# One transformer layer: latent attention, convolution and a mixture of experts

A Trainium2 kernel in Tile, and a series of changes to it. Each change is traced through the code, then its result is given.

The kernel normalises the embedded tokens, computes latent attention beside a gated 31-tap convolution, adds the output projection and residual, and then ranks tokens per expert for a mixture-of-experts block. Many fp32 operands are split into a rounded part `hi` and a remainder `lo`, and `mm3` adds three tensor-engine products in a PSUM bank, while the scalar, vector and gpsimd engines make the splits and do the elementwise work. Working memory includes a set of fixed slots of 8 KiB per partition reached through `slot(i)`, four rotating single-buffer tiles from `tmp()`, and PSUM banks whose counts `bank` fixes: three "pj", two "tr" and one each of "st", "cn" and "cv". Data dependencies on these tiles and slots order the engines, and `pin` additionally keeps program order on an engine while that engine is in `ordered`.

## The inputs

The reference program's inputs, by name, type and shape:

~~~text
x: float32 [1, 512, 1024]
positions: int32 [1, 512]
emb_ln_g: float32 [1024]
emb_ln_b: float32 [1024]
w_in: float32 [1, 1024, 1696]
q_norm_g: float32 [1, 384]
w_qb: float32 [1, 384, 768]
kv_norm_g: float32 [1, 256]
w_kvb: float32 [1, 256, 1024]
conv_w: float32 [1, 31, 512]
conv_b: float32 [1, 512]
conv_ln_g: float32 [1, 512]
conv_ln_b: float32 [1, 512]
w_o: float32 [1, 1024, 1024]
ln1_g: float32 [1, 1024]
ln1_b: float32 [1, 1024]
w_router: float32 [1, 1024, 16]
w_gate: float32 [1, 16, 1024, 2048]
w_up: float32 [1, 16, 1024, 2048]
w_down: float32 [1, 16, 2048, 1024]
ln2_g: float32 [1, 1024]
ln2_b: float32 [1, 1024]
~~~

## The kernel

This version passes the check below. Parts that the changes do not touch are left out, as marked.

~~~python
from contextlib import ExitStack, contextmanager
import concourse.bass as bass
import concourse.tile as tile
from concourse import mybir
from concourse._compat import with_exitstack
F32 = mybir.dt.float32
F32R = mybir.dt.float32r
BF16 = mybir.dt.bfloat16
I32 = mybir.dt.int32
AF = mybir.ActivationFunctionType
OP = mybir.AluOpType
AX = mybir.AxisListType
D, S, TT, DC = 1024, 512, 4, 8
HEADS, NOPE, ROPE, VD = 8, 64, 32, 64
QR, KVR, CC, CW = 384, 256, 512, 31
E, CAP, FF = 16, 64, 2048
ALPHA = 2.0 ** 0.25
LN_EPS, RMS_EPS = 1e-5, 1e-6
QK_SCALE = (NOPE + ROPE) ** -0.5
MAGIC = 12582912.0
INV_2PI = 0.15915494309189535
PI_LO = 3.1415925
PREFETCH, LATE = 22, 14
WIN_GROUPS = (("a01", 672, 256), ("g01", 1184, 256), ("q1", 256, 256), ("q2", 512, 160), ("q0", 0, 256),
              ("a23", 928, 256), ("g23", 1440, 256))
def two_pi_parts():
    import numpy as np
    rest, parts = 2 * np.pi, []
    for bits in (8, 8, 8):
        e = int(np.floor(np.log2(rest)))
        q = 2.0 ** (e - bits + 1)
        p = float(np.floor(rest / q) * q)
        parts.append(p)
        rest -= p
    parts.append(float(np.float32(rest)))
    return parts
@with_exitstack
def layer_kernel(ctx, tc, x, positions, emb_ln_g, emb_ln_b, w_in, q_norm_g, w_qb, kv_norm_g, w_kvb,
# ... lines 39 to 42 left out
    nc.alloc_sbuf_tensor("arena", [128, 20 * 2048], F32)
    slots = ctx.enter_context(tc.tile_pool(name="slots", bufs=1))
    keep = ctx.enter_context(tc.tile_pool(name="keep", bufs=1))
    low = [0]
    @contextmanager
    def filler(after=0):
        saved = tc.cur_priority
        low[0] = max(low[0], 100000 + after)
        tc.cur_priority = low[0]
        yield
        low[0] = tc.cur_priority
        tc.cur_priority = saved
    pairs = ((14, 8), (9, 11), (17, 6), (15, 16), (12, 13), (0, 1), (18, 7), (10, 2), (3, 4), (5, 19))
    place = {i: 2 * b + h for b, pair in enumerate(pairs) for h, i in enumerate(pair)}
    handles = {}
    def slot(i, dt=F32):
        if (i, dt) not in handles:
            handles[i, dt] = nc.alloc_sbuf_tensor_at(f"s{len(handles)}", [128, 2048], dt,
                                                     offset=base + place[i] * 8192)
        return handles[i, dt].ap()
    def big_tile(b):
        if b not in handles:
            handles[b] = nc.alloc_sbuf_tensor_at(f"b{b}", [128, 4096], F32, offset=base + b * 16384)
        return handles[b].ap()
    def quarters(t):
        return [t[:, j * 512:(j + 1) * 512] for j in range(4)]
    def bcast(v, n):
        return bass.AP(tensor=v.tensor, offset=v.offset, ap=[[0, 128], [1, n]])
    def rows(v, n):
        return bass.AP(tensor=v.tensor, offset=v.offset, ap=[[128, n], [1, 128]])
# ... lines 73 to 75 left out
    first_chunks = [i for i in first_chunks if i < LATE] + list(range(16, 16 + PREFETCH - LATE - 2))
    def take_big(back=True):
        b = ring.pop(0)
        if back:
            ring.append(b)
        return big_tile(b)
    def quarter_tile(q, dt=F32):
        return slots.tile([128, S], dt, name=f"q{q}")
    def pair_tile(dt=F32R):
        return slots.tile([128, 2, S], dt, name="sq", bufs=2)
    def source(i, n):
        e, r = divmod(i, 24)
        k, c = divmod(r, 8)
        if k < 2:
            rows = (w_gate, w_up)[k][0, e, c // 2 * 256:c // 2 * 256 + 256, :]
            v = rows.rearrange("(p a) n -> p a n", a=2)
            return v[:, c % 2:c % 2 + n, :]
        rows = w_down[0, e, c // 2 * 512:c // 2 * 512 + 512, :]
        v = rows.rearrange("(p a m) n -> p a (m n)", a=2, m=2)
        return v[:, c % 2:c % 2 + n, :]
# ... lines 96 to 129 left out
    ident = keep.tile([128, 128], F32, name="ident")
    nc.vector.tensor_scalar(ident, jp, 0.0, None, op0=OP.is_equal)
    before = keep.tile([128, 128], BF16, name="before")
    nc.vector.tensor_scalar(before, jp, 0.0, None, op0=OP.is_gt)
    halves = keep.tile([128, 128], F32, name="halves")
# ... lines 135 to 140 left out
    ag = keep.tile([128, TT, 2], F32, name="ag")
    nc.vector.tensor_copy(ag[:, :, 1], tok_i)
    second = keep.tile([128, 1], F32, name="second")
    nc.vector.tensor_scalar(second, ag[:, 0, 1:2], 64.0, None, op0=OP.is_ge)
    idx = keep.tile([128, 1], I32, name="idx")
    ones_b = keep.tile([128, 128], BF16, name="ones_b")
    nc.vector.memset(ones_b, 1.0)
    nc.gpsimd.iota(iota_i, pattern=[[1, CAP]], base=0, channel_multiplier=0)
    iota = keep.tile([128, CAP], F32, name="iota")
    nc.vector.tensor_copy(iota, iota_i)
    gb = keep.tile([128, 4 * DC], F32, name="gb")
    gbp = keep.tile([128, 2, DC], F32, name="gbp")
    half_n = keep.tile([128, 1], F32, name="half_n")
    nc.vector.memset(half_n, -0.5)
    h1 = keep.tile([128, TT, D], F32, name="h1")
    aff = keep.tile([128, TT, E], F32, name="aff")
    pos = keep.tile([128, TT, E], F32, name="pos")
    first_ring = [i for pair in pairs for i in pair]
    ring = list(range(len(pairs)))
    ordered = set()
    def pin(engine, ins):
        if engine in ordered:
            tc.keep_in_program_order(ins)
    def tensor(ins):
        pin(nc.tensor, ins)
    def vector(ins):
        pin(nc.vector, ins)
    def scalar(ins):
        pin(nc.scalar, ins)
    def rstd_of(mv):
        nc.gpsimd.tensor_scalar(mv[:, 2:3], mv[:, 1:2], LN_EPS, None, op0=OP.add)
        nc.gpsimd.tensor_tensor(mv[:, 2:3], mv[:, 2:3], half_n, op=OP.pow)
        vector(nc.vector.scalar_tensor_tensor(mv[:, 3:4], mv[:, 0:1], -1.0, mv[:, 2:3], op0=OP.mult, op1=OP.mult))
    def split(hi, lo, src, eng):
        scalar(nc.scalar.activation(hi, src, AF.Identity))
        pin(eng, eng.tensor_tensor(lo, src, hi.bitcast(F32), op=OP.subtract))
    lost = keep.tile([128, 2, TT, TT + 1], F32, name="lost")
    nc.vector.memset(lost, 0.0)
    nc.vector.tensor_scalar(lost[:, :, :, TT], ag[:, None, :, 1].to_broadcast([128, 2, TT]), 1.0 - S, None, op0=OP.add)
    def compare(e, t, here, mask):
        tensor(nc.tensor.transpose(here, aff[:, t, e:e + 1].to_broadcast([128, 128]), ident))
        for u in range(t + 1):
            vector(nc.vector.scalar_tensor_tensor(mask[:, u], here, aff[:, u, e:e + 1], ones_b if u < t else before,
                                                  op0=OP.is_le, op1=OP.mult, accum_out=lost[:, e % 2, u, t:t + 1]))
    def count(t, sums, mask):
        for u in range(t + 1):
            tensor(nc.tensor.matmul(sums[:, t:t + 1], mask[:, u], ones_b[:, :1], start=u == 0, stop=u == t))
    def rank(e, sums):
        both = keep.tile([128, TT], F32, name="both", bufs=2)
        nc.vector.reduce_sum(both, lost[:, e % 2], axis=AX.X)
        nc.vector.tensor_tensor(pos[:, :, e], sums, both, op=OP.subtract)
    def mask_tile(pool, bufs=4):
        return pool.tile([128, TT, 128], BF16, name="mask", bufs=bufs)
    def mm3(p, a, b, start, stop, **kw):
        tensor(nc.tensor.matmul(p, a[0], b[0], start=start, stop=False, **kw))
        tensor(nc.tensor.matmul(p, a[0], b[1], start=False, stop=False, **kw))
        tensor(nc.tensor.matmul(p, a[1], b[0], start=False, stop=stop, **kw))
    with ExitStack() as pre:
        tp = pre.enter_context(tc.tile_pool(name="pre", bufs=1))
        ps = pre.enter_context(tc.tile_pool(name="pre_ps", bufs=1, space=bass.MemoryType.PSUM))
        def bank(kind="pj"):
            return ps.tile([128, 512], F32, name=kind, bufs={"pj": 3, "tr": 2, "st": 1, "cn": 1, "cv": 1}[kind])
        n_tmp = [0]
        def tmp():
            n_tmp[0] += 1
            return quarter_tile(n_tmp[0] % 4)
        lat = quarters(slot(18))
        s19 = slot(19)
        G, V = nc.gpsimd, nc.vector
        xv = [h1[:, t, :] for t in range(TT)]
        for t in range(TT):
            nc.sync.dma_start(xv[t], x[0, t * 128:(t + 1) * 128, :])
        vrows = [tp.tile([n, 128], F32, name=f"vrow{i}") for i, n in enumerate((16, 17))]
        row_of = lambda r: (0, r) if r < 16 else (1, r - 16) if r < 33 else (2, r - 33)
        col = {}
        def load_rows(vectors):
            r0 = sum(n for n, _ in col.values())
            for name, v, n in vectors:
                i, r = row_of(r0)
                nc.scalar.dma_start(vrows[i][r:r + n, :], rows(v, n))
                col[name] = (n, r0)
                r0 += n
        raws = {}
        win_slots = [(6, 7), (8, 9), (10, 11), (12, 13)]
        def load_win(g):
            name, c0, n = WIN_GROUPS[g]
            raw = slot((14, 15, 0, 1, 14, 15, 14)[g])[:, :8 * n].rearrange("p (c n) -> p c n", c=8)
            src = w_in[0, :, c0:c0 + n].rearrange("(c p) n -> p c n", p=128)
            raws[g] = raw
            return [lambda a=a: nc.sync.dma_start(raw[:, 4 * a:4 * a + 4], src[:, 4 * a:4 * a + 4]) for a in range(2)]
        win = {}
        def split_win(g):
            name, c0, n = WIN_GROUPS[g]
            raw = raws.pop(g)
            hi, lo = (slot(i, F32R).rearrange("p (c n) -> p c n", c=8) for i in win_slots[g % 4])
            for j in range(2):
                win[c0 + 128 * j] = (hi, lo, 128 * j)
                for a in range(2):
                    cs, ns = slice(4 * a, 4 * a + 4), slice(128 * j, 128 * j + 128)
                    if name == "q2" and j:
                        for c in range(4 * a, 4 * a + 4):
                            kb = raw[:, c, None, 128:160].to_broadcast([128, 4, ROPE])
                            h4, l4 = (z[:, c, 128:].rearrange("p (r n) -> p r n", r=4) for z in (hi, lo))
                            nc.scalar.activation(h4, kb, AF.Identity)
                            pin(nc.gpsimd, nc.gpsimd.tensor_tensor(l4, kb, h4.bitcast(F32), op=OP.subtract))
                    else:
                        split(hi[:, cs, ns], lo[:, cs, ns], raw[:, cs, ns], nc.gpsimd)
                    yield
        l0, l1 = load_win(0), load_win(1)
        for ld in (l0[0], l1[0]):
            ld()
        load_rows((("eg", emb_ln_g, 8), ("eb", emb_ln_b, 8)))
        for ld in (l0[1], l1[1]):
            ld()
        small = quarter_tile(5)
        vcol, cw = small[:, :65], small[:, 72:72 + 4 * CW].rearrange("p (a b) -> p a b", a=4)
        wr2 = small[:, 200:200 + 2 * DC * E].rearrange("p (c a e) -> p c a e", c=DC, a=2)
        wr_b, rinv = small[:, 456:456 + E], small[:, 472:472 + TT * HEADS].rearrange("p (t h) -> p t h", t=TT)
        def to_columns(a, b):
            pv = bank("cn")
            nc.tensor.transpose(pv[:, :b - a], vrows[row_of(a)[0]], ident[:b - a, :b - a])
            nc.vector.tensor_copy(vcol[:, a:b], pv[:, :b - a])
        to_columns(0, 16)
        def vc(name, i):
            return vcol[:, col[name][1] + i:col[name][1] + i + 1]
        ones_f = tmp()[:, :128]
        nc.vector.memset(ones_f, 1.0)
        ones_r = tp.tile([128, 128], F32R, name="ones_r")
        nc.vector.tensor_copy(ones_r, ones_f)
        def run(*gens):
            for g in gens:
                for _ in g:
                    pass
        def idle(n, kind="pj"):
            p = bank(kind)
            for _ in range(n):
                tensor(nc.tensor.matmul(p[:, :128], ident, ident, start=True, stop=True))
        idle(30, "cv")
        hhi = quarters(slot(2, F32R)) + quarters(slot(3, F32R))
        hlo = quarters(slot(4, F32R)) + quarters(slot(5, F32R))
        hT = list(zip(hhi, hlo))
        sp0, sp1 = split_win(0), split_win(1)
        mve = [tp.tile([128, 4], F32, name="mve", bufs=4) for _ in range(TT)]
        def xhat(t):
            mv = mve[t]
            vector(nc.vector.scalar_tensor_tensor(mv[:, 3:4], mv[:, 0:1], -1.0, mv[:, 2:3], op0=OP.mult, op1=OP.mult))
            if t % 2:
                vector(nc.vector.tensor_scalar(xv[t], xv[t], mv[:, 2:3], mv[:, 3:4], op0=OP.mult, op1=OP.add))
            else:
                scalar(nc.scalar.activation(xv[t], xv[t], AF.Identity, scale=mv[:, 2:3], bias=mv[:, 3:4]))
        ordered.update((nc.vector, nc.gpsimd))
        for t in range(TT):
            st = tp.tile([128, 2, 6], F32, name="st", bufs=2)
            mv = mve[t]
            for a in range(2):
                vector(nc.vector.bn_stats(st[:, a, :], xv[t][:, a * 512:(a + 1) * 512]))
                if a == 0 and t > 1:
                    xhat(t - 2)
            vector(nc.vector.bn_aggr(mv[:, 0:2], st))
            pin(G, nc.gpsimd.tensor_scalar(mv[:, 2:3], mv[:, 1:2], LN_EPS, None, op0=OP.add))
            pin(G, nc.gpsimd.tensor_tensor(mv[:, 2:3], mv[:, 2:3], half_n, op=OP.pow))
        ordered.add(nc.scalar)
        xhat(2)
        xhat(3)
        next(sp0)
        for c in range(DC):
            p = bank("tr")
            for t in range(TT):
                nc.tensor.transpose(p[:, t * 128:(t + 1) * 128], xv[t][:, c * 128:(c + 1) * 128], ident)
            scalar(nc.scalar.activation(hhi[c], p, AF.Identity, scale=vc("eg", c), bias=vc("eb", c)))
            hf = tmp()
            vector(nc.vector.tensor_scalar(hf, p, vc("eg", c), vc("eb", c), op0=OP.mult, op1=OP.add))
            vector(nc.vector.tensor_tensor(hlo[c], hf, hhi[c].bitcast(F32), op=OP.subtract))
            next((sp1, sp0)[c % 2], None)
        run(sp0, sp1)
        ordered.clear()
        def project(c0, kind="pj"):
            p = bank(kind)
            hi, lo, j = win[c0]
            for c in range(DC):
                mm3(p, (hi[:, c, j:j + 128], lo[:, c, j:j + 128]), hT[c], c == 0, c == DC - 1)
            return p
        load_rows((("qg", q_norm_g, 3), ("kg", kv_norm_g, 2), ("cb", conv_b, 4), ("cg", conv_ln_g, 4),
                   ("cbb", conv_ln_b, 4)))
        cwrow = lat[2][:CW]
        nc.scalar.dma_start(cwrow, conv_w[0])
        rr = tp.tile([128, 2], F32, name="rr")
        nc.scalar.dma_start(rr, rope_rows)
        pos_i = lat[3].bitcast(I32)
        nc.scalar.dma_start(pos_i, bcast(positions, S))
        to_columns(16, 33)
        pw = bank("cn")
        for j in range(4):
            nc.tensor.transpose(pw[:, j * CW:(j + 1) * CW], cwrow[:, j * 128:(j + 1) * 128], ident[:CW, :CW])
        nc.vector.tensor_scalar(cw, pw[:, :4 * CW].rearrange("p (a b) -> p a b", a=4), 0.5, None, op0=OP.mult)
        HP = S + CW - 1
        hp = [s19[:, j * HP:(j + 1) * HP] if j < 3 else tp.tile([128, HP], F32, name="hp") for j in range(4)]
        cva = quarters(slot(16))
        for j in range(4):
            nc.gpsimd.memset(hp[j][:, 0:CW // 2], 0.0)
            nc.gpsimd.memset(hp[j][:, HP - CW // 2:HP], 0.0)
        def glu(j, n_act=0, sg=None):
            pa = project(QR + KVR + ROPE + j * 128)
            pg = project(QR + KVR + ROPE + CC + j * 128)
            sg = tmp() if sg is None else sg
            nc.scalar.activation(sg, pg, AF.Tanh, scale=0.5)
            nc.vector.scalar_tensor_tensor(hp[j][:, CW // 2:CW // 2 + S], sg, 1.0, pa, op0=OP.add, op1=OP.mult)
            src = [hp[j][:, k:k + S] for k in range(CW)]
            w = [cw[:, j, k:k + 1] for k in range(CW)]
            part = bank("cv")
            for k in range(n_act):
                if k:
                    pt = tmp()
                    nc.scalar.activation(pt, src[k], AF.Identity, scale=w[k])
                    nc.gpsimd.tensor_tensor(cva[j], cva[j], pt, op=OP.add)
                else:
                    nc.scalar.activation(cva[j], src[k], AF.Identity, scale=w[k], bias=vc("cb", j))
            with filler():
                for k in range(n_act, CW):
                    if k == 0:
                        nc.vector.tensor_scalar(part, src[k], w[k], vc("cb", j), op0=OP.mult, op1=OP.add)
                    else:
                        nc.vector.scalar_tensor_tensor(part if k < CW - 1 else cva[j], src[k], w[k],
                                                       cva[j] if k == n_act else part, op0=OP.mult, op1=OP.add)
        sinS, cosT = lat[2:]
        def rope_tables():
            posf = tmp()
            nc.vector.tensor_copy(posf, pos_i)
            ang = tmp()
            nc.vector.tensor_scalar(ang, posf, rr[:, 0:1], None, op0=OP.mult)
            kk = tmp()
            nc.vector.tensor_scalar(kk, ang, INV_2PI, MAGIC, op0=OP.mult, op1=OP.add)
            nc.vector.tensor_scalar(kk, kk, MAGIC, None, op0=OP.subtract)
            for part in two_pi_parts():
                nc.vector.scalar_tensor_tensor(ang, kk, -part, ang, op0=OP.mult, op1=OP.add)
            nc.vector.tensor_scalar(ang, ang, PI_LO, -PI_LO, op0=OP.min, op1=OP.max)
            nc.scalar.activation(sinS, ang, AF.Sin, scale=rr[:, 1:2])
            nc.scalar.activation(cosT, ang, AF.Sin, scale=0.5)
            nc.vector.tensor_tensor(cosT, cosT, cosT, op=OP.mult)
            nc.vector.tensor_scalar(cosT, cosT, -2.0, 1.0, op0=OP.mult, op1=OP.add)
        def squares(p, total=None):
            sf = tmp()
            nc.scalar.activation(sf, p, AF.Square)
            if total is not None:
                nc.gpsimd.tensor_tensor(sf, total, sf, op=OP.add)
            return sf
        def add_up(pst, total):
            sq = pair_tile()
            split(sq[:, 0], sq[:, 1], total, nc.gpsimd)
            for i in range(2):
                nc.tensor.matmul(pst, ones_r, sq[:, i], start=i == 0, stop=i == 1)
        def root(p, scale, eps, rs):
            m = tmp()
            nc.vector.tensor_tensor(m.rearrange("p (t n) -> p t n", t=TT), p.rearrange("p (t n) -> p t n", t=TT),
                                    ident[:, None, :].to_broadcast([128, TT, 128]), op=OP.mult)
            nc.vector.reduce_sum(rs, m.rearrange("p (t n) -> p t n", t=TT), axis=AX.X)
            nc.gpsimd.tensor_scalar(rs, rs, scale, eps, op0=OP.mult, op1=OP.add)
            nc.gpsimd.tensor_tensor(rs, rs, half_n.to_broadcast([128, TT]), op=OP.pow)
        def root_row(p, scale, eps):
            rs = tp.tile([128, TT], F32, name="rs", bufs=2)
            root(p, scale, eps, rs)
            r = bank("cn")
            for t in range(TT):
                nc.tensor.transpose(r[:, t * 128:(t + 1) * 128], rs[:, t:t + 1].to_broadcast([128, 128]), ident)
            return r
        shuf = [(i + 16) % 32 for i in range(32)]
        def rope(p, dst):
            raw = tmp()
            nc.scalar.activation(raw, p, AF.Identity)
            sh = tmp()
            nc.vector.stream_shuffle(sh, raw, shuf)
            nc.gpsimd.tensor_tensor(raw, raw, cosT, op=OP.mult)
            nc.vector.tensor_tensor(sh, sh, sinS, op=OP.mult)
            nc.vector.tensor_tensor(sh, raw, sh, op=OP.add)
            split(dst[0], dst[1], sh, nc.gpsimd)
        def load(g):
            for ld in load_win(g):
                ld()
        load(2)
        load(3)
        glu(0, 3)
        rope_tables()
        run(split_win(2))
        load(4)
        load(5)
        glu(1, 3)
        run(split_win(3))
        s0, s1, s17 = slot(0, F32R), slot(1, F32R), slot(17, F32R)
        cqn = list(zip(quarters(s0)[:3], quarters(s1)[:3]))
        ckvn = list(zip((quarters(s0)[3], quarters(s1)[3]), quarters(s17)[:2]))
        kraw = lat[:2]
        sq = None
        pst = bank("st")
        for j in range(2):
            p = project(QR + j * 128)
            nc.scalar.activation(kraw[j], p, AF.Identity)
            sq = squares(p, sq)
            run(split_win(4)) if j else None
        load(6)
        pk = project(QR + KVR)
        add_up(pst, sq)
        kpe = (quarters(s17)[3], quarter_tile(4, F32R))
        rope(pk, kpe)
        run(split_win(5))
        wq_raw = []
        def load_wq(b):
            t = slot(15 - b)[:, :1152].rearrange("p (c n) -> p c n", c=3)
            nc.sync.dma_start(t, w_qb[0, :, b * 384:(b + 1) * 384].rearrange("(c p) n -> p c n", p=128))
            wq_raw.append(t)
        load_wq(0)
        sq = None
        for j in range(3):
            p = project(j * 128)
            if j == 0:
                r = root_row(pst, 1.0 / KVR, RMS_EPS)
                for i, (hi, lo) in enumerate(ckvn):
                    nc.vector.scalar_tensor_tensor(kraw[i], kraw[i], vc("kg", i), r, op0=OP.mult, op1=OP.mult)
                    split(hi, lo, kraw[i], nc.gpsimd)
            nc.scalar.activation(cqn[j][0], p, AF.Identity, scale=vc("qg", j))
            nc.vector.scalar_tensor_tensor(cqn[j][1], p, vc("qg", j), cqn[j][0].bitcast(F32), op0=OP.mult, op1=OP.subtract)
# ... lines 461 to 466 left out
        rq = tp.tile([128, TT], F32, name="rq")
# ... lines 468 to 471 left out
        for b in range(2):
            w4 = wq_raw[b].rearrange("p c (h f) -> p c h f", h=4)
            for c in range(3):
# ... lines 475 to 478 left out
                split(hi, lo, w4[:, c, :, NOPE:], nc.gpsimd)
        wkvb = slot(15).rearrange("p (c n) -> p c n", c=2)
        nc.sync.dma_start(wkvb, w_kvb[0].rearrange("(c p) n -> p c n", p=128))
        s6, s7 = quarters(slot(6, F32R)), quarters(slot(7, F32R))
        wkn, wv = list(zip(s6[:2], s6[2:])), list(zip(s7[:2], s7[2:]))
        for w, o in ((wkn, 0), (wv, NOPE)):
            for c in range(2):
                hi, lo = (z.rearrange("p (h f) -> p h f", h=HEADS) for z in w[c])
                split(hi, lo, wkvb[:, c, :].rearrange("p (h f) -> p h f", h=HEADS)[:, :, o:o + 64], nc.gpsimd)
        qr = {}
        def rotary(g):
            p = bank("cn")
            for c in range(3):
                w = tuple(wqr[c][:, k * 256 + g * 128:k * 256 + (g + 1) * 128] for k in range(2))
                mm3(p, w, cqn[c], c == 0, c == 2)
            qr[g] = pair_tile()
            rope(p, (qr[g][:, 0], qr[g][:, 1]))
        rotary(0)
        rotary(1)
        glu(3, 4, kraw[0])
        qk = []
        for r in range(2):
            e, o = (quarters(slot(4 - 2 * r + s, F32R)) for s in range(2))
            qk.append((e[0:2], e[2:4], o[0:2], o[2:4]))
        zero = tp.tile([128, 1], F32, name="zero")
        nc.vector.memset(zero, 0.0)
        def copy_to(k, dst, src, r0):
            if k:
                nc.gpsimd.tensor_tensor(dst, src, zero[r0:r0 + dst.shape[0]].to_broadcast(dst.shape), op=OP.add)
            else:
                nc.scalar.activation(dst, src, AF.Identity)
        def same_rows(qe, ke, qo, ko):
            for k in range(2):
                copy_to(k, ke[k][64:96], kpe[k][64:96].bitcast(F32), 64)
                copy_to(k, ko[k][0:64], kpe[k][0:64].bitcast(F32), 0)
                copy_to(0, qo[k][0:32], zero[:32].to_broadcast([32, S]), 0)
        same_rows(*qk[0])
        def heads(i, w, n, src, even, odd, kind):
            p = bank(kind)
            for c in range(n):
                mm3(p, tuple(z[:, i * 128:(i + 1) * 128] for z in w[c]), src[c], c == 0, c == n - 1)
            split(even[0][0:64], even[1][0:64], p[0:64], nc.vector)
            split(odd[0][64:128], odd[1][64:128], p[64:128], nc.vector)
        def keys(i, kind="cn"):
            qe, ke, qo, ko = qk[i % 2]
            heads(i, wkn, 2, ckvn, ke, ko, kind)
        def queries(i, kind="cn"):
            qe, ke, qo, ko = qk[i % 2]
            heads(i, wqn, 3, cqn, qe, qo, kind)
            for n, dst in ((2 * (i % 2), [z[64:96] for z in qe]), (2 * (i % 2) + 1, [z[32:64] for z in qo])):
                for k in range(2):
                    copy_to(k, dst[k], qr[i // 2][32 * n:32 * n + 32, k, :].bitcast(F32), 32 * n)
        keys(0, "tr")
        queries(0, "tr")
        vt = quarters(slot(14))
        for i in range(4):
            p = bank()
            for c in range(2):
                mm3(p, tuple(z[:, i * 128:(i + 1) * 128] for z in ckvn[c]), wv[c], c == 0, c == 1)
            nc.scalar.activation(vt[i], p, AF.Identity)
        same_rows(*qk[1])
        wo, raw_wo = {}, {}
        def load_wo(half, q, r):
            t = slot(r)
            if half == 0:
                nc.sync.dma_start(t.rearrange("p (c n) -> p c n", c=2),
                                  w_o[0, q * 256:q * 256 + 256, :].rearrange("(c p) n -> p c n", p=128))
            else:
                nc.sync.dma_start(t.rearrange("p (c n) -> p c n", c=4),
                                  w_o[0, 512:, q * 512:q * 512 + 512].rearrange("(c p) n -> p c n", p=128))
            return t.rearrange("p (c n) -> p c n", c=2)
        def split_wo(half, q, raw, pair, engines):
            hi, lo = (slot(i, F32R).rearrange("p (c n) -> p c n", c=2) for i in pair)
            for a in range(2):
                for c in range(2):
                    cs = slice(a * 512, (a + 1) * 512)
                    split(hi[:, c, cs], lo[:, c, cs], raw[:, c, cs], engines[2 * c + a])
                    i = (2 * q + c, a) if half == 0 else (4 + 2 * c + a, q)
                    wo[i] = tuple(z[:, c, cs] for z in (hi, lo))
                    yield
        def pieces(n):
            for i in range(n):
                next(wo_split[i % 2], None)
        vrows.append(tp.tile([32, 128], F32, name="vrow0"))
        load_rows((("g1", ln1_g, 8), ("b1", ln1_b, 8), ("g2", ln2_g, 8), ("b2", ln2_b, 8)))
        to_columns(33, 65)
        nc.vector.tensor_copy(gb, vcol[:, 33:65])
        vrowp = tmp()[:DC, :256]
        for a, v in enumerate((ln1_g, ln1_b)):
            nc.scalar.dma_start(vrowp[4 * a:4 * a + 4, :],
                                bass.AP(tensor=v.tensor, offset=v.offset, ap=[[256, 4], [1, 256]]))
        pv = bank("cn")
        for a in range(2):
            nc.tensor.transpose(pv[:, a * DC:(a + 1) * DC], vrowp.rearrange("p (n a) -> p a n", a=2)[:, a],
                                ident[:DC, :DC])
        nc.vector.tensor_copy(gbp.rearrange("p v (j a) -> p a v j", a=2),
                              pv[:, :2 * DC].rearrange("p (a v j) -> p a v j", a=2, v=2))
        nc.scalar.dma_start(wr2[:, :, 1], w_router[0].rearrange("(c p) n -> p c n", p=128))
        for a in range(2):
            nc.vector.tensor_tensor(wr2[:, :, a], wr2[:, :, 1], gb[:, a * DC:(a + 1) * DC, None].to_broadcast([128, DC, E]),
                                    op=OP.mult)
        ones_f = tmp()[:, :128]
# ... lines 581 to 589 left out
        for a, v in enumerate((emb_ln_g, emb_ln_b)):
            for half in range(2):
                nc.sync.dma_start(emb_gb[a][half], bcast(v[half * 512:(half + 1) * 512], 512))
        def residual(t, half):
            cs = slice(half * 512, (half + 1) * 512)
            for a, op in enumerate((OP.mult, OP.add)):
                tc.keep_in_program_order(
                    nc.gpsimd.tensor_tensor(xv[t][:, cs], xv[t][:, cs], emb_gb[a][half], op=op))
# ... lines 598 to 600 left out
        def scores(i, t):
# ... lines 602 to 607 left out
            for s in range(2):
                h = 2 * i + s
                m = tp.tile([128, 1], F32, name="mx", bufs=4)
# ... lines 611 to 631 left out
        def p_v(i, a):
            if a == 0:
                po[i] = bank("st")
            for k in range(TT):
                for s in range(2):
                    h = 2 * i + s
                    nc.tensor.matmul(po[i][s * 64:(s + 1) * 64, a * 256:(a + 1) * 256], vt[k][:, h * VD:(h + 1) * VD],
                                     pT[i, a][:, s, k, :], start=k == 0, stop=k == TT - 1)
# ... lines 640 to 651 left out
        def conv_mean():
            total = lat[0]
            for j in range(1, 4):
                nc.gpsimd.tensor_tensor(total, total if j > 1 else cva[0], cva[j], op=OP.add)
            p = bank("cn")
            add_up(p, total)
            return p
        def conv_norm(pm):
            sq = None
            for j in range(4):
                nc.vector.scalar_tensor_tensor(cva[j], pm, -1.0 / CC, cva[j], op0=OP.mult, op1=OP.add)
                sf = lat[j % 2]
                nc.scalar.activation(sf, cva[j], AF.Square)
                if j:
                    nc.vector.tensor_tensor(sf, sq, sf, op=OP.add)
                sq = sf
            p = bank("cn")
            add_up(p, sq)
            return p
        def conv_out(pvv):
            cr = root_row(pvv, 1.0 / CC, LN_EPS)
            cg_hi = quarters(slot(19, F32R))
            cg_lo = [z[:, a] for z in (pair_tile(), pair_tile()) for a in range(2)]
            for j in range(4):
                nc.vector.tensor_tensor(cva[j], cva[j], cr, op=OP.mult)
                sf = lat[j % 2]
                nc.scalar.activation(sf, cva[j], AF.Silu, scale=vc("cg", j), bias=vc("cbb", j))
                split(cg_hi[j], cg_lo[j], sf, nc.gpsimd)
                grp.append((cg_hi[j], cg_lo[j]))
        wo_split = []
        def at(n):
            if n == 9:
                raw_wo[0] = load_wo(0, 0, 15), load_wo(0, 1, 6)
            if n == 10:
                wo_split.extend((split_wo(0, 0, raw_wo[0][0], (12, 13), (G, G, V, G)),
                                 split_wo(0, 1, raw_wo[0][1], (0, 1), (V, G, V, G))))
            if 10 < n < 15:
                pieces(2)
            if n == 15:
                raw_wo[1] = load_wo(1, 0, 6), load_wo(1, 1, 15)
            if 1 <= n < 9:
                residual((n - 1) // 2, (n - 1) % 2)
        units = [(i, t) for i in range(4) for t in range(TT)]
        scores(0, 0)
        scores(0, 1)
        for n, (i, t) in enumerate(units):
            if n + 2 < len(units):
                scores(*units[n + 2])
            transpose_p(i, t)
            if t == 0 and i < 3:
                keys(i + 1)
            if t == 1 and i < 3:
                queries(i + 1)
            if n and units[n - 1][1] % 2:
                pi, pt_ = units[n - 1]
                p_v(pi, pt_ // 2)
# ... lines 708 to 713 left out
        st1 = [tp.tile([128, 2, 6], F32, name="st1", bufs=4) for _ in range(TT)]
        def output(half, t, n):
            cs = slice(n * 512, (n + 1) * 512)
            p = bank()
            for c in range(4 * half, 4 * half + 4):
                mm3(p, tuple(z[:, t * 128:(t + 1) * 128] for z in grp[c]), wo[c, n],
                    c == 4 * half, c == 4 * half + 3)
                yield
            seg = xv[t][:, cs]
            if half:
                nc.vector.tensor_tensor(seg, p, seg, op=OP.add)
                nc.vector.bn_stats(st1[t][:, n, :], seg)
            else:
                nc.vector.scalar_tensor_tensor(seg, seg, ALPHA, p, op0=OP.mult, op1=OP.add)
        def take(steps, n=5):
            for _ in range(n):
                next(steps, None)
        for t in range(2):
            for n in range(2):
                take(output(0, t, n))
        pm = conv_mean()
        for n in range(2):
            take(output(0, 2, n))
        run(split_wo(1, 0, raw_wo[1][0], (2, 3), (G, G, V, V)))
        pvv = conv_norm(pm)
        run(split_wo(1, 1, raw_wo[1][1], (4, 5), (G, G, G, V)))
        for n in range(2):
            take(output(0, 3, n))
        conv_out(pvv)
        stream(13)
        hTt, mvs = {}, {}
        def turn(t, q):
            seg = xv[t][:, q * 512:(q + 1) * 512]
            p = bank("tr")
            for c in range(4):
                tensor(nc.tensor.transpose(p[:, c * 128:(c + 1) * 128], seg[:, c * 128:(c + 1) * 128], ident))
            hTt[t, q] = tmp()
            nc.scalar.activation(hTt[t, q], p, AF.Identity)
        def moments(t):
            mvs[t] = mv = tp.tile([128, 4], F32, name="mv1", bufs=4)
            nc.vector.bn_aggr(mv[:, 0:2], st1[t])
            rstd_of(mv)
        sums, firsts = bank("cn"), [bank("cv"), bank("st")]
        def first_counts(e):
            return firsts[e][:, 256:256 + TT]
        def logits(t, q):
            return sums[:, (2 * t + q) * E:(2 * t + q + 1) * E]
        def route(t, q):
            for c in range(4 * q, 4 * q + 4):
                tensor(nc.tensor.matmul(logits(t, q), hTt[t, q][:, (c % 4) * 128:(c % 4 + 1) * 128], wr[:, c, :],
                                        start=c % 4 == 0, stop=c % 4 == 3))
        def affinity(t):
            lg = tp.tile([128, 2, E], F32, name="lg", bufs=2)
# ... lines 767 to 770 left out
            sm = tp.tile([128, 4], F32, name="sm", bufs=2)
            vector(nc.vector.reduce_max(sm[:, 0:1], lg, axis=AX.X, negate=True))
            ex = tp.tile([128, E], F32, name="ex", bufs=2)
            nc.scalar.activation(ex, lg, AF.Exp, bias=sm[:, 0:1], accum_out=sm[:, 1:2])
            yield
            vector(nc.vector.reciprocal(sm[:, 2:3], sm[:, 1:2]))
            vector(nc.vector.tensor_scalar(aff[:, t, :], ex, sm[:, 2:3], None, op0=OP.mult))
        def normalise(t):
            tc.keep_in_program_order(
                nc.scalar.activation(xv[t], xv[t], AF.Identity, scale=mvs[t][:, 2:3], bias=mvs[t][:, 3:4]))
        masks = {}
        def begin_ranks(t, e):
            masks[t, e] = mask_tile(tp)
            compare(e, t, firsts[e][:, t % 2 * 128:(t % 2 + 1) * 128], masks[t, e])
        def end_ranks(t):
            for e in range(2):
                count(t, first_counts(e), masks.pop((t, e)))
        order = [(t, n) for n in range(2) for t in range(TT)]
        ordered.add(nc.tensor)
        begun, ended, known = 0, 0, 0
        for k in range(len(order)):
            steps = output(1, *order[k])
            take(steps, 2)
            if k:
# ... lines 795 to 835 left out
    wk = ctx.enter_context(tc.tile_pool(name="work", bufs=2))
    ps = ctx.enter_context(tc.tile_pool(name="moe_ps", bufs=1, space=bass.MemoryType.PSUM))
    def spread(dst, c0, scale):
        for q in range(2):
            p = ps.tile([128, 512], F32, name="sg", bufs=2)
            for c in range(4):
                cc = c0 + 4 * q + c
                nc.tensor.transpose(p[:, c * 128:(c + 1) * 128], gb[:, cc:cc + 1].to_broadcast([128, 128]), ident)
            nc.scalar.activation(dst[:, q * 512:(q + 1) * 512], p, AF.Identity, scale=scale)
    def residual_pieces():
        t4 = take_big()
        gb_l = [t4[:, a * D:(a + 1) * D] for a in range(2)]
        for a in range(2):
            spread(gb_l[a], a * DC, ALPHA)
        for i in range(2 * TT):
            t, cs = i // 2, slice(i % 2 * 512, (i % 2 + 1) * 512)
            r = t4[:, 2048 + i % 4 * 512:2048 + (i % 4 + 1) * 512]
            nc.gpsimd.tensor_tensor(r, h1[:, t, cs], gb_l[0][:, cs], op=OP.mult)
            nc.gpsimd.tensor_tensor(r, r, gb_l[1][:, cs], op=OP.add)
            yield
            nc.vector.tensor_tensor(acc[t][:, cs], acc[t][:, cs], r, op=OP.add)
    def gather(pair):
        oh = wk.tile([128, TT, 2 * CAP], F32, name="oh", bufs=1)
        xg = wk.tile([128, DC, 2 * CAP], F32, name="xg", bufs=1)
# ... lines 860 to 865 left out
        for c0 in range(0, DC, 2):
            p = ps.tile([128, 512], F32, name="sg", bufs=2)
# ... lines 868 to 875 left out
    def choice(pair):
# ... lines 877 to 882 left out
        pg = ps.tile([128, 512], F32, name="tr")
        g = []
        for x, src in enumerate((oh, turned)):
            p = ps.tile([128, 512], F32, name="sg", bufs=2)
# ... lines 887 to 894 left out
        gates = wk.tile([128, 4], F32, name="gates", bufs=2)
        nc.vector.tensor_copy(gates, pg[:, :4])
        chosen[pair] = g, gates
    def gated(py, gates, s, parts):
        for x in range(2):
            rs, h = slice(x * 64, (x + 1) * 64), x ^ s
            gate = gates[rs, 2 * h + s:2 * h + s + 1] if s == 0 else gates[rs, 3 - 2 * x:4 - 2 * x]
            hi, lo = parts[h]
            nc.scalar.activation(hi[rs], py[rs], AF.Identity, scale=gate)
            nc.vector.scalar_tensor_tensor(lo[rs], py[rs], gate, hi[rs].bitcast(F32), op0=OP.mult, op1=OP.subtract)
    def scatter(pair, alone):
        g, _ = chosen.pop(pair)
        for t in range(TT):
            pp = [ps.tile([128, 512], F32, name="sg", bufs=2) for _ in range(2)]
# ... lines 909 to 922 left out
    def last_rows():
        nc.vector.tensor_copy(ag[:, :, 0], aff[:, :, E - 1])
        p = ps.tile([128, 512], F32, name="sg", bufs=2)
        for hf in range(2):
            for t in range(TT):
                nc.tensor.matmul(p[hf * 64:(hf + 1) * 64, :2], hot[E // 2 - 1][:, t, CAP:], ag[:, t],
                                 start=t == 0, stop=t == TT - 1)
        gi = wk.tile([128, 2], F32, name="gi", bufs=1)
        nc.vector.tensor_copy(gi, p[:, :2])
        nc.vector.scalar_tensor_tensor(idx, gi[:, 1:2], 2.0, second, op0=OP.mult, op1=OP.add)
        return gi[:, 0:1]
    def norm_rows():
        for t in (0, 2, 1, 3):
            r, o = acc[t], h1[:, t, :]
            st2 = wk.tile([128, 2, 6], F32, name="st2", bufs=2)
            for a in range(2):
                nc.vector.bn_stats(st2[:, a, :], r[:, a * 512:(a + 1) * 512])
            mv = wk.tile([128, 4], F32, name="mv2", bufs=4)
# ... lines 941 to 951 left out
    def ranks(e):
        pr = ps.tile([128, 512], F32, name="tr")
        ms = []
        for t in range(TT + 1):
            if t < TT:
                ms.append(mask_tile(wk, 2))
                compare(e, t, pr[:, t % 2 * 128:(t % 2 + 1) * 128], ms[t])
            if t:
                count(t - 1, pr[:, 256:256 + TT], ms[t - 1])
            yield
        rank(e, pr[:, 256:256 + TT])
    def step(gen):
        next(gen, None)
# ... lines 965 to 970 left out
    for e in range(E):
        pair, s = divmod(e, 2)
        last = e == E - 1
        pgu = [ps.tile([128, 2, 512], F32, name=f"gu{k}") for k in range(2)]
# ... lines 975 to 987 left out
        for k, j in order:
# ... lines 989 to 992 left out
            if last and (k, j) == (1, 0):
                py = ps.tile([128, 512], F32, name="py")
# ... lines 995 to 1051 left out
        if not last:
            py = ps.tile([128, 512], F32, name="py")
        hT2 = pair_tile(F32).rearrange("p b (j n) -> p b j n", j=4)
        for b in range(2):
            p = ps.tile([128, 512], F32, name="sg", bufs=2) if b else ps.tile([128, 512], F32, name="tr")
# ... lines 1057 to 1065 left out
        if last:
            eps2 = keep.tile([128, 1], F32, name="eps2")
            nc.vector.memset(eps2, LN_EPS)
            warm = keep.tile([128, 1], F32, name="warm")
# ... lines 1070 to 1091 left out
    st = wk.tile([128, 6], F32, name="st", bufs=1)
    nc.vector.bn_stats(st, py)
    mv = wk.tile([128, 5], F32, name="mvr", bufs=1)
    nc.vector.bn_aggr(mv[:, 0:2], st)
    pm = ps.tile([128, 512], F32, name="tr")
# ... lines 1097 to 1108 left out
_INS = ["x", "positions", "emb_ln_g", "emb_ln_b", "w_in", "q_norm_g", "w_qb", "kv_norm_g", "w_kvb",
        "conv_w", "conv_b", "conv_ln_g", "conv_ln_b", "w_o", "ln1_g", "ln1_b", "w_router",
        "w_gate", "w_up", "w_down", "ln2_g", "ln2_b"]
def _rope_rows():
    import numpy as np
    half = ROPE // 2
    inv = (np.float32(10000.0) ** (-np.arange(half, dtype=np.float32) / np.float32(half))).astype(np.float32)
    p = np.arange(128)
    return np.stack([inv[p % half], np.where(p % ROPE < half, -1.0, 1.0)], axis=1).astype(np.float32)
def kernel(**inputs):
# ... lines 1119 to 1123 left out
    for name in _INS + ["rope_rows"]:
        a = np.ascontiguousarray(_rope_rows() if name == "rope_rows" else inputs[name])
        arrays[f"in_{name}_dram"] = a
        args.append(nc.dram_tensor(f"in_{name}_dram", a.shape, mybir.dt.from_np(a.dtype), kind="ExternalInput").ap())
    args.append(nc.dram_tensor("out_0_dram", (1, S, D), F32, kind="ExternalOutput").ap())
# ... lines 1129 to 1133 left out
~~~

## The check

Each version is built for the chip and then run in the instruction-level simulator with its race detector on. The run must end, and the outputs must be finite and agree with the reference within bounds. A version can fail by a data race (a PSUM bank conflict among them), a semaphore race, a deadlock, NaN or inf, wrong values, a read of memory that it has not written, or a refusal by the build. The simulator fills memory that was never written with NaN and refuses most reads of bytes that still belong to an earlier tile. Tile gives a tile its slot at its first write; tiles of one tag take their slots in the order in which the code first writes them, while other ready work may be reordered; a deadlock over slots is found when the kernel is built.

## Change 1, to the kernel above

~~~diff
--- before.py
+++ after.py
@@ -299,10 +299,10 @@
             vector(nc.vector.bn_aggr(mv[:, 0:2], st))
             pin(G, nc.gpsimd.tensor_scalar(mv[:, 2:3], mv[:, 1:2], LN_EPS, None, op0=OP.add))
             pin(G, nc.gpsimd.tensor_tensor(mv[:, 2:3], mv[:, 2:3], half_n, op=OP.pow))
-        ordered.add(nc.scalar)
         xhat(2)
         xhat(3)
-        next(sp0)
+        for sp in (sp0, sp1, sp0, sp1):
+            next(sp)
         for c in range(DC):
             p = bank("tr")
             for t in range(TT):
@@ -311,7 +311,6 @@
             hf = tmp()
             vector(nc.vector.tensor_scalar(hf, p, vc("eg", c), vc("eb", c), op0=OP.mult, op1=OP.add))
             vector(nc.vector.tensor_tensor(hlo[c], hf, hhi[c].bitcast(F32), op=OP.subtract))
-            next((sp1, sp0)[c % 2], None)
         run(sp0, sp1)
         ordered.clear()
         def project(c0, kind="pj"):
~~~

The change issues two pieces each of sp0 and sp1 before the transpose loop, leaves the rest to run(sp0, sp1), and no longer adds nc.scalar to ordered. Two things are to be checked: whether every piece of hi and lo is written before project reads win, and whether the pinned vector and gpsimd instructions depend only on work that can complete with the scalar queue unpinned.

`split_win` yields four times per group: `j` in 0, 1 and, inside it, `a` in 0, 1. A piece covers four of eight chunks and 128 of 256 columns. The four `next(sp)` calls issue both `a` halves of `j = 0` for each group, which sets `win` keys 672 and 1184. `run(sp0, sp1)` issues the two `j = 1` pieces of each, which sets 800 and 1312. All 8 pieces stand in the code ahead of `glu(0, 3)` and `glu(1, 3)`, whose `project` calls read those four keys, so the matmuls depend on complete `hi` and `lo`.

The pinned gpsimd order is eight `mv` instructions, then eight subtracts. A subtract needs `raw` and the scalar copy `hi`, which reads `raw` alone. On the vector engine, `xhat(t)` needs the `pow` of `t`, fed by an earlier `bn_aggr`. `hf` needs `p`, and `hlo[c]` needs `hf` and `hhi[c]`; their transposes need `xv`, finished by `xhat`. Each scalar activation therefore depends only on instructions ahead of its pinned readers, and a "tr" bank frees after its activation and `hf`.

Verdict: it passes the check.

Result: the version passed the check.

## Change 2, to the kernel above

~~~diff
--- before.py
+++ after.py
@@ -322,11 +322,11 @@
             return p
         load_rows((("qg", q_norm_g, 3), ("kg", kv_norm_g, 2), ("cb", conv_b, 4), ("cg", conv_ln_g, 4),
                    ("cbb", conv_ln_b, 4)))
-        cwrow = lat[2][:CW]
+        cwrow = tmp()[:CW]
         nc.scalar.dma_start(cwrow, conv_w[0])
         rr = tp.tile([128, 2], F32, name="rr")
         nc.scalar.dma_start(rr, rope_rows)
-        pos_i = lat[3].bitcast(I32)
+        pos_i = tmp().bitcast(I32)
         nc.scalar.dma_start(pos_i, bcast(positions, S))
         to_columns(16, 33)
         pw = bank("cn")
~~~

The change moves cwrow and pos_i from lat[2] and lat[3] to two tiles from tmp(). Two things are to be checked: whether the transposes into pw have read cwrow before its tag's next tile is first written, and whether pos_i has had its last read, in rope_tables, before the first write of the next tile of its tag, counting the tmp() calls of glu(0, 3).

Each `tmp()` raises `n_tmp[0]` by one and uses tag `q{n % 4}`, and the pool "slots" has `bufs=1`. `ones_f` is call 1 and the eight `hf` tiles are calls 2 to 9. So `cwrow` is call 10 on q2 and `pos_i` is call 11 on q3. In `glu(0, 3)`, `sg` is call 12 on q0, and the two `pt` tiles are call 13 on q1 and call 14 on q2. The first write of call 14 is scaled by `w[2]`, a column of `cw`; `cw` is computed from `pw` after all four transposes have read `cwrow`. The q2 slot changes hands safely.

In `rope_tables`, `posf` is call 15, and 15 % 4 is 3: tag q3 again, with `pos_i` still in the only slot. The first write of `posf` is `nc.vector.tensor_copy(posf, pos_i)`, and this instruction is also the read that `pos_i` is kept for. The copy needs the slot, and the slot is released only after the copy. Two tiles must be live in one buffer, so the circle closes on a single instruction and the build deadlocks there.

Verdict: it deadlocks.

Result: the version deadlocked.

~~~text
DeadlockException: Deadlock detected!
Tile q3_412 (needed by I-413, InstTensorCopy from kernel.py::368) is waiting for a slot of tag 'q3' (without tag= or offset=, a tile's tag is its name) of pool 'slots' (bufs=1); all of that tag's slots are held by q3_296.
Tile pj_719 (needed by I-720, InstMatmult from kernel.py::195) is waiting for a slot of tag 'pj' (without tag= or offset=, a tile's tag is its name) of pool 'pre_ps' (bufs=3); all of that tag's slots are held by pj_557, pj_624, pj_673.
Tile q2_717 (needed by I-718, InstActivation from kernel.py::383) is waiting for a slot of tag 'q2' (without tag= or offset=, a tile's tag is its name) of pool 'slots' (bufs=1); all of that tag's slots are held by q2_611.
If the tiles on a line above must be live at the same time, raise bufs= for their tag or give some of them another tag.
[cut]
~~~

## Change 3, to the kernel above

~~~diff
--- before.py
+++ after.py
@@ -528,15 +528,14 @@
             for n, dst in ((2 * (i % 2), [z[64:96] for z in qe]), (2 * (i % 2) + 1, [z[32:64] for z in qo])):
                 for k in range(2):
                     copy_to(k, dst[k], qr[i // 2][32 * n:32 * n + 32, k, :].bitcast(F32), 32 * n)
-        keys(0, "tr")
-        queries(0, "tr")
+        keys(0, "pj")
+        queries(0, "pj")
         vt = quarters(slot(14))
         for i in range(4):
             p = bank()
             for c in range(2):
                 mm3(p, tuple(z[:, i * 128:(i + 1) * 128] for z in ckvn[c]), wv[c], c == 0, c == 1)
             nc.scalar.activation(vt[i], p, AF.Identity)
-        same_rows(*qk[1])
         wo, raw_wo = {}, {}
         def load_wo(half, q, r):
             t = slot(r)
~~~

The change gives keys(0) and queries(0) "pj" banks instead of "tr" banks and removes the call same_rows(*qk[1]). Two things are to be checked: whether each "pj" bank is released by its split before the three-buffer rotation needs it again, and whether the shared rows of ke, ko and qo in qk[1] hold the rotary keys and zeros when scores first reads them.

`keys(0, "pj")` and `queries(0, "pj")` take one bank each, and four banks for `vt` follow: six tiles over three buffers. A head bank is read by two `split` calls, that is two scalar copies and two vector subtracts into slots 4 and 5; a `vt` bank is read by one scalar copy. These readers need only their own bank, the `hi` copied from it, and free destinations. The `hlo` values in slots 4 and 5 are read by `project` calls issued earlier, so each bank comes free in turn.

For `r = 1`, `slot(4 - 2 * r + s, F32R)` selects slots 2 and 3. `keys(1)` writes `ke` rows 0:64 and `ko` rows 64:128; `queries(1)` writes `qe` rows 0:96 and `qo` rows 32:128. `same_rows(*qk[0])` writes slots 4 and 5. Rows 64:96 of `ke`, 0:64 of `ko` and 0:32 of `qo` thus keep the slots' old contents: `hhi[2:4]`, `hhi[6:8]` and `hhi[4:6]`. These are finite written numbers, so nothing is NaN, but pairs 1 and 3, heads 2, 3, 6 and 7, score normalised tokens instead of rotary keys and zeros. The output values are wrong.

Verdict: it gives wrong values.

Result: the version gave wrong values.

~~~text
output 0 (1, 512, 1024): relative error 4.381e-01 (under 2e-2 is asked for); farthest at (0, 152, 216): 7.113617420196533 for -24.46186637878418
~~~

## Change 4, to the kernel above

~~~diff
--- before.py
+++ after.py
@@ -422,9 +422,9 @@
         rope_tables()
         run(split_win(2))
         load(4)
+        glu(1)
+        run(split_win(3))
         load(5)
-        glu(1, 3)
-        run(split_win(3))
         s0, s1, s17 = slot(0, F32R), slot(1, F32R), slot(17, F32R)
         cqn = list(zip(quarters(s0)[:3], quarters(s1)[:3]))
         ckvn = list(zip((quarters(s0)[3], quarters(s1)[3]), quarters(s17)[:2]))
@@ -495,7 +495,7 @@
             rope(p, (qr[g][:, 0], qr[g][:, 1]))
         rotary(0)
         rotary(1)
-        glu(3, 4, kraw[0])
+        glu(3, 4)
         qk = []
         for r in range(2):
             e, o = (quarters(slot(4 - 2 * r + s, F32R)) for s in range(2))
~~~

The change runs glu(1) with all taps on the vector engine, issues load(5) after split_win(3), and lets glu(3, 4) take sg from tmp(). Two things are to be checked: whether every tile in the shifted tmp() rotation has its last read before its tag's next first write, and whether raw in slot 15 is filled after its earlier readers and before split_win(5).

A tag of `tmp()` returns every fourth call, so shifting the count renames tags; among `tmp()` tiles, only reuses that span `glu(1)` or `glu(3, 4)` change. With `ones_f` as call 1 and `hf` as 2 to 9, `posf`, `ang` and `kk` are calls 13, 14 and 15, `sg` of `glu(1)` is 16, and the two `squares` tiles are 17 and 18. Calls 17, 18 and 19, the last of them `raw` in `rope(pk, kpe)`, reuse the tags of `posf`, `ang` and `kk`, whose readers all lie inside `rope_tables` and need no tile after `kk`. In `glu(3, 4)`, `sg` and three `pt` tiles take four consecutive calls, hence four tags, last held by the `raw` and `sh` tiles of the two `rotary` calls, which are read inside `rope`; `sg` is last read by the write of `hp[j]`. In `glu(1)`, tap 0 writes `part` with the bias, and taps 1 to 30 add to it, so the sum is complete.

Group 5 uses slot 15, as group 1 did. `sp1` issued the reads of group 1 before `load(2)`, so the DMA of `load(5)` waits for those reads. `load(5)` sets `raws[5]` and precedes `run(split_win(5))`, whose splits depend on that DMA; `load_wq(0)` writes slot 15 only afterwards. Both places hold.

Verdict: it passes the check.

Result: the version passed the check.

## Change 5, on top of change 1

~~~diff
--- before.py
+++ after.py
@@ -224,7 +224,7 @@
         win_slots = [(6, 7), (8, 9), (10, 11), (12, 13)]
         def load_win(g):
             name, c0, n = WIN_GROUPS[g]
-            raw = slot((14, 15, 0, 1, 14, 15, 14)[g])[:, :8 * n].rearrange("p (c n) -> p c n", c=8)
+            raw = slot(14 + g % 2)[:, :8 * n].rearrange("p (c n) -> p c n", c=8)
             src = w_in[0, :, c0:c0 + n].rearrange("(c p) n -> p c n", p=128)
             raws[g] = raw
             return [lambda a=a: nc.sync.dma_start(raw[:, 4 * a:4 * a + 4], src[:, 4 * a:4 * a + 4]) for a in range(2)]
@@ -271,11 +271,6 @@
             for g in gens:
                 for _ in g:
                     pass
-        def idle(n, kind="pj"):
-            p = bank(kind)
-            for _ in range(n):
-                tensor(nc.tensor.matmul(p[:, :128], ident, ident, start=True, stop=True))
-        idle(30, "cv")
         hhi = quarters(slot(2, F32R)) + quarters(slot(3, F32R))
         hlo = quarters(slot(4, F32R)) + quarters(slot(5, F32R))
         hT = list(zip(hhi, hlo))
@@ -321,11 +316,11 @@
             return p
         load_rows((("qg", q_norm_g, 3), ("kg", kv_norm_g, 2), ("cb", conv_b, 4), ("cg", conv_ln_g, 4),
                    ("cbb", conv_ln_b, 4)))
-        cwrow = lat[2][:CW]
+        cwrow = tmp()[:CW]
         nc.scalar.dma_start(cwrow, conv_w[0])
         rr = tp.tile([128, 2], F32, name="rr")
         nc.scalar.dma_start(rr, rope_rows)
-        pos_i = lat[3].bitcast(I32)
+        pos_i = tmp().bitcast(I32)
         nc.scalar.dma_start(pos_i, bcast(positions, S))
         to_columns(16, 33)
         pw = bank("cn")
@@ -338,10 +333,10 @@
         for j in range(4):
             nc.gpsimd.memset(hp[j][:, 0:CW // 2], 0.0)
             nc.gpsimd.memset(hp[j][:, HP - CW // 2:HP], 0.0)
-        def glu(j, n_act=0, sg=None):
+        def glu(j, n_act=0):
             pa = project(QR + KVR + ROPE + j * 128)
             pg = project(QR + KVR + ROPE + CC + j * 128)
-            sg = tmp() if sg is None else sg
+            sg = tmp()
             nc.scalar.activation(sg, pg, AF.Tanh, scale=0.5)
             nc.vector.scalar_tensor_tensor(hp[j][:, CW // 2:CW // 2 + S], sg, 1.0, pa, op0=OP.add, op1=OP.mult)
             src = [hp[j][:, k:k + S] for k in range(CW)]
@@ -417,13 +412,13 @@
                 ld()
         load(2)
         load(3)
-        glu(0, 3)
+        glu(0)
         rope_tables()
         run(split_win(2))
         load(4)
+        glu(1)
+        run(split_win(3))
         load(5)
-        glu(1, 3)
-        run(split_win(3))
         s0, s1, s17 = slot(0, F32R), slot(1, F32R), slot(17, F32R)
         cqn = list(zip(quarters(s0)[:3], quarters(s1)[:3]))
         ckvn = list(zip((quarters(s0)[3], quarters(s1)[3]), quarters(s17)[:2]))
@@ -494,7 +489,7 @@
             rope(p, (qr[g][:, 0], qr[g][:, 1]))
         rotary(0)
         rotary(1)
-        glu(3, 4, kraw[0])
+        glu(3, 4)
         qk = []
         for r in range(2):
             e, o = (quarters(slot(4 - 2 * r + s, F32R)) for s in range(2))
@@ -527,15 +522,14 @@
             for n, dst in ((2 * (i % 2), [z[64:96] for z in qe]), (2 * (i % 2) + 1, [z[32:64] for z in qo])):
                 for k in range(2):
                     copy_to(k, dst[k], qr[i // 2][32 * n:32 * n + 32, k, :].bitcast(F32), 32 * n)
-        keys(0, "tr")
-        queries(0, "tr")
+        keys(0, "pj")
+        queries(0, "pj")
         vt = quarters(slot(14))
         for i in range(4):
             p = bank()
             for c in range(2):
                 mm3(p, tuple(z[:, i * 128:(i + 1) * 128] for z in ckvn[c]), wv[c], c == 0, c == 1)
             nc.scalar.activation(vt[i], p, AF.Identity)
-        same_rows(*qk[1])
         wo, raw_wo = {}, {}
         def load_wo(half, q, r):
             t = slot(r)
@@ -548,16 +542,14 @@
             return t.rearrange("p (c n) -> p c n", c=2)
         def split_wo(half, q, raw, pair, engines):
             hi, lo = (slot(i, F32R).rearrange("p (c n) -> p c n", c=2) for i in pair)
-            for a in range(2):
-                for c in range(2):
+            for c in range(2):
+                for a in range(2):
                     cs = slice(a * 512, (a + 1) * 512)
                     split(hi[:, c, cs], lo[:, c, cs], raw[:, c, cs], engines[2 * c + a])
-                    i = (2 * q + c, a) if half == 0 else (4 + 2 * c + a, q)
-                    wo[i] = tuple(z[:, c, cs] for z in (hi, lo))
-                    yield
-        def pieces(n):
-            for i in range(n):
-                next(wo_split[i % 2], None)
+            for c in range(2):
+                for n in range(2):
+                    i = (2 * q + c, n) if half == 0 else (4 + 2 * c + n, q)
+                    wo[i] = tuple(z[:, c, n * 512:(n + 1) * 512] for z in (hi, lo))
         vrows.append(tp.tile([32, 128], F32, name="vrow0"))
         load_rows((("g1", ln1_g, 8), ("b1", ln1_b, 8), ("g2", ln2_g, 8), ("b2", ln2_b, 8)))
         to_columns(33, 65)
@@ -677,16 +669,13 @@
                 nc.scalar.activation(sf, cva[j], AF.Silu, scale=vc("cg", j), bias=vc("cbb", j))
                 split(cg_hi[j], cg_lo[j], sf, nc.gpsimd)
                 grp.append((cg_hi[j], cg_lo[j]))
-        wo_split = []
         def at(n):
             if n == 9:
                 raw_wo[0] = load_wo(0, 0, 15), load_wo(0, 1, 6)
-            if n == 10:
-                wo_split.extend((split_wo(0, 0, raw_wo[0][0], (12, 13), (G, G, V, G)),
-                                 split_wo(0, 1, raw_wo[0][1], (0, 1), (V, G, V, G))))
-            if 10 < n < 15:
-                pieces(2)
-            if n == 15:
+            if n == 11:
+                split_wo(0, 0, raw_wo[0][0], (12, 13), (G, G, V, G))
+            if n == 13:
+                split_wo(0, 1, raw_wo[0][1], (0, 1), (V, G, V, G))
                 raw_wo[1] = load_wo(1, 0, 6), load_wo(1, 1, 15)
             if 1 <= n < 9:
                 residual((n - 1) // 2, (n - 1) % 2)
@@ -733,9 +722,9 @@
         pm = conv_mean()
         for n in range(2):
             take(output(0, 2, n))
-        run(split_wo(1, 0, raw_wo[1][0], (2, 3), (G, G, V, V)))
+        split_wo(1, 0, raw_wo[1][0], (2, 3), (G, G, V, V))
         pvv = conv_norm(pm)
-        run(split_wo(1, 1, raw_wo[1][1], (4, 5), (G, G, G, V)))
+        split_wo(1, 1, raw_wo[1][1], (4, 5), (G, G, G, V))
         for n in range(2):
             take(output(0, 3, n))
         conv_out(pvv)
@@ -784,6 +773,10 @@
         def end_ranks(t):
             for e in range(2):
                 count(t, first_counts(e), masks.pop((t, e)))
+        def idle(n):
+            p = bank()
+            for _ in range(n):
+                tensor(nc.tensor.matmul(p[:, :128], ident, ident, start=True, stop=True))
         order = [(t, n) for n in range(2) for t in range(TT)]
         ordered.add(nc.tensor)
         begun, ended, known = 0, 0, 0
~~~

The change alternates raw between slots 14 and 15, moves cwrow and pos_i to tmp(), drops the scalar taps of glu(0) and glu(1), makes split_wo a plain function, moves idle and removes same_rows(*qk[1]). Two things are to be checked: whether pos_i is last read before its tag's next tile is first written, and whether the shared rows of qk[1] are filled before scores reads them.

`cwrow` is `tmp()` call 10 on q2 and `pos_i` is call 11 on q3, after `ones_f` and eight `hf` tiles. `glu(0)` has `n_act` 0, so it makes one call: `sg`, call 12 on q0. Then `posf` is call 13 on q1, `ang` call 14 on q2 and `kk` call 15 on q3. `kk` is written from `ang`, `ang` from `posf`, and `posf` is the copy of `pos_i`, so the last read of `pos_i` is complete before `kk` needs q3. This place holds.

`qk[1]` lies in slots 2 and 3. `keys(1)` writes `ke` rows 0:64 and `ko` rows 64:128, and `queries(1)` writes `qe` rows 0:96 and `qo` rows 32:128. The remaining call, `same_rows(*qk[0])`, writes slots 4 and 5. So `ke` rows 64:96, `ko` rows 0:64 and `qo` rows 0:32 still carry `hhi`, which occupied slots 2 and 3 and is finite. For `i` equal to 1 and 3, heads 2, 3, 6 and 7, the scores include token activations where the rotary keys and zeros belong. The attention weights, and with them the output, are wrong without any NaN.

Verdict: it gives wrong values.

Result: the version gave wrong values.

~~~text
output 0 (1, 512, 1024): relative error 4.381e-01 (under 2e-2 is asked for); farthest at (0, 152, 216): 7.113617897033691 for -24.46186637878418
~~~
